# A change to a kernel

A Trainium2 kernel in raw Bass. Each change is traced through the code before it is run; then its result is given, and at the end why.

## The inputs

From the reference program:

~~~python
D_MODEL = 1024
BATCH = 1
SEQ = 256
DEPTH = 1
DEC_BATCH = 8
DEC_SEQ = 4
PAST_LEN = 2048
PAGE_SIZE = 128
H_A = 4
DK_A = 128
DV_A = 128
D_A = H_A * DK_A
DV_TOT_A = H_A * DV_A
HGRN_CHUNK = 64
H_B = 8
HD_B = 64
D_B = H_B * HD_B
LORA_W = 64
LORA_A = 64
LORA_G = 128
RW_START = 2 * D_A + 2 * DV_TOT_A
RW_COLS = 3 * D_B + LORA_W + LORA_A + LORA_G
GATE_START = RW_START + RW_COLS
D_IN = GATE_START + 2 * D_MODEL
N_EXPERTS = 32
TOP_K = 4
D_FF = 1024
SWIGLU_LIMIT = 7.0
SWIGLU_ALPHA = 1.702
MOE_BLOCK = 128
EPS = 1e-6
RWKV_GN_EPS = 64e-5
kernel_name = "hgrn2_rwkv7_gated_moe_decode_step"
_drawn_inputs = setup_inputs
def setup_inputs(seed: int = 0) -> dict:
    key = jax.random.key(seed)
    ks = jax.random.split(key, 32)
    def nrm(k, shape, scale):
        return jax.random.normal(k, shape, jnp.float32) * scale
    return {
        "x_prompt": nrm(ks[0], (BATCH, SEQ, D_MODEL), 1.0),
        "x_sample": nrm(ks[1], (DEC_BATCH, DEC_SEQ, D_MODEL), 1.0),
        "state_hgrn": nrm(ks[2], (DEPTH, DEC_BATCH, H_A, DK_A, DV_A), 0.5),
        "state_rwkv": nrm(ks[3], (DEPTH, DEC_BATCH, H_B, HD_B, HD_B), 0.3),
        "state_shift": nrm(ks[4], (DEPTH, DEC_BATCH, D_MODEL), 1.0),
        "norm1_w": 1.0 + nrm(ks[5], (DEPTH, D_MODEL), 0.02),
        "w_in": nrm(ks[6], (DEPTH, D_MODEL, D_IN), D_MODEL ** -0.5),
        "hgrn_lb_logits": nrm(ks[7], (DEPTH + 1, D_A), 0.5),
        "hgrn_gnorm_w": 1.0 + nrm(ks[8], (DEPTH, DV_A), 0.02),
        "rwkv_mu": jax.random.uniform(ks[9], (DEPTH, RW_COLS), jnp.float32),
        "rwkv_w0": nrm(ks[10], (DEPTH, D_B), 0.5),
        "rwkv_w2": nrm(ks[11], (DEPTH, LORA_W, D_B), 0.5 * LORA_W ** -0.5),
        "rwkv_a0": nrm(ks[12], (DEPTH, D_B), 0.1),
        "rwkv_a2": nrm(ks[13], (DEPTH, LORA_A, D_B), 0.5 * LORA_A ** -0.5),
        "rwkv_g2": nrm(ks[14], (DEPTH, LORA_G, D_B), LORA_G ** -0.5),
        "rwkv_k_k": 0.85 + nrm(ks[15], (DEPTH, D_B), 0.02),
        "rwkv_k_a": 1.0 + nrm(ks[16], (DEPTH, D_B), 0.02),
        "rwkv_r_k": nrm(ks[17], (DEPTH, H_B, HD_B), 0.1),
        "rwkv_ln_w": 1.0 + nrm(ks[18], (DEPTH, D_B), 0.02),
        "rwkv_ln_b": nrm(ks[19], (DEPTH, D_B), 0.02),
        "w_branch_a": nrm(ks[20], (DEPTH, DV_TOT_A, D_MODEL), DV_TOT_A ** -0.5),
        "w_branch_b": nrm(ks[21], (DEPTH, D_B, D_MODEL), D_B ** -0.5),
        "w_out": nrm(ks[22], (DEPTH, D_MODEL, D_MODEL), D_MODEL ** -0.5),
        "norm2_w": 1.0 + nrm(ks[23], (DEPTH, D_MODEL), 0.02),
        "router_w": nrm(ks[24], (DEPTH, D_MODEL, N_EXPERTS), D_MODEL ** -0.5),
        "router_b": nrm(ks[25], (DEPTH, N_EXPERTS), 0.01),
        "expert_w_gu": nrm(ks[26], (DEPTH, N_EXPERTS, D_MODEL, 2 * D_FF), D_MODEL ** -0.5),
        "expert_b_gu": nrm(ks[27], (DEPTH, N_EXPERTS, 2 * D_FF), 0.01),
        "expert_w_down": nrm(ks[28], (DEPTH, N_EXPERTS, D_FF, D_MODEL), D_FF ** -0.5),
        "expert_b_down": nrm(ks[29], (DEPTH, N_EXPERTS, D_MODEL), 0.01),
        "final_norm_w": 1.0 + nrm(ks[30], (D_MODEL,), 0.02),
    }
def setup_inputs(seed=0):
    import zlib
    import numpy as np
    out = dict(_drawn_inputs(seed))
    spreads = {}
    factors = {'rwkv_k_k': 3.53, 'expert_b_gu': 8.0, 'expert_b_down': 8.0, 'final_norm_w': 2.764}
    for name, (base, spread) in spreads.items():
        noise = np.random.default_rng([zlib.crc32(name.encode()), seed]).standard_normal(out[name].shape)
        drawn = base * np.exp(spread * noise) if base else spread * noise
        out[name] = __import__('jax').numpy.asarray(drawn.astype(out[name].dtype))
    for name, factor in factors.items():
        out[name] = (out[name] * factor).astype(out[name].dtype)
    return out
~~~

## The kernel

This version passes the check below. Parts that the changes do not touch are left out, as marked.

~~~python
from contextlib import ExitStack
import concourse.bass as bass
from concourse import mybir
P = 128
F32 = mybir.dt.float32
I32 = mybir.dt.int32
BF16 = mybir.dt.bfloat16
U32 = mybir.dt.uint32
ALU = mybir.AluOpType
ACT = mybir.ActivationFunctionType
AX = mybir.AxisListType
D = 1024
KT = D // P
NP_, NS = 256, 32
NB, TS = 8, 4
NT = NP_ + NS
NX = NT + NB
TILES = [(0, 128), (128, 128), (256, 32)]
HA, DA = 4, 128
HB, DB = 8, 64
DR = HB * DB
C = 32
NC_P = NP_ // C
FM = 4 * NT
NE, TOPK = 32, 4
DFF = 1024
EPS = 1e-6
GN_EPS = 64e-5
LIMIT, ALPHA = 7.0, 1.702
W_SCALE = -0.6065306597126334
SLOTS = 64
OVER = (NT * TOPK) // (SLOTS + 1)
BLOCKS = NE + OVER
TABS = BLOCKS + 2
TW = 7
RING, CH = 12, 2048
RING_MIX = 4
CPC = 256
N_IN = 23
MIX_CHUNKS = N_IN + 4 + 4
ECH = 12
def bcast(ap, shape):
    return ap.to_broadcast(shape)
def layer_kernel(nc, x_prompt, x_sample, state_hgrn, state_rwkv, state_shift, norm1_w, w_in, hgrn_lb_logits,
# ... lines 45 to 49 left out
    with ctx:
        def sb(name, cols, dt=F32, rows=P):
            return ctx.enter_context(nc.sbuf_tensor(name, [rows, cols], dt))
        def sem(name):
            return ctx.enter_context(nc.semaphore(name))
# ... lines 55 to 57 left out
        def take(n):
            a = arena[:, at[0]:at[0] + n]
            at[0] += n
            return a
        ident = take(128)
# ... lines 63 to 66 left out
        before = take(128)
# ... lines 68 to 96 left out
        PL, HR, ZR = scratch[:, 0:5952], scratch[:, 5952:11072], scratch[:, 11072:16384]
# ... lines 98 to 104 left out
        par_rows = scratch[:, 11072 + 3 * D:11072 + 3 * D + 128]
# ... lines 106 to 121 left out
        bank = [ctx.enter_context(nc.psum_tensor(f"bank{i}", [P, 512], F32)) for i in range(8)]
        late = sb("late", 136)
        lt = [0]
        def ltake(n):
            a = late[:, lt[0]:lt[0] + n]
            lt[0] += n
            return a
# ... lines 129 to 133 left out
        ramp = ones64
        ramp_i = fm[11].bitcast(I32)[:, 0:2 * SLOTS]
        rw_sb = fm[9][:, 512:512 + KT * NE]
        tab = fm[11][:, 720:720 + TABS * TW]
        st2 = ltake(96)
        st3 = ltake(24)
        gselc, selc = ltake(2 * TW)[:, :], st3[:, 15:18]
# ... lines 141 to 149 left out
        def rtake(n):
            a = arena[:, rt[0]:rt[0] + n]
            rt[0] += n
            return a
        lg, v8, i8f, gk = rtake(96), rtake(24), rtake(24), rtake(12)
        gsum, Mk, M, Rk = rtake(6), rtake(384), rtake(96), rtake(96)
        dst_e, off_e, dest, Ck = rtake(96), rtake(NE), rtake(12), rtake(NE)
        nov, ovend, ramp64, btf = rtake(NE), rtake(NE), rtake(64), rtake(64)
        wte, pmod = rtake(96), rtake(1)
        qk, inb, sk = (rtake(3 * TABS * TOPK) for _ in range(3))
        le = qk[:, 0:(TABS - NE) * NE]
        wT = fm[1][0:NE, 0:NT]
        bt = ctx.enter_context(nc.sbuf_tensor("block_table", [1, 64], I32))
        nblk = ctx.enter_context(nc.sbuf_tensor("block_count", [1, 2], I32))
        i8 = ctx.enter_context(nc.sbuf_tensor("expert_index", [P, 24], U32))
        braw = arena[:, off_lora:off_lora + 2 * DFF]
        bdn = arena[0:NE, off_lnw:off_lnw + D]
        bgu3 = fm[6][:, 0:DFF].bitcast(BF16)
# ... lines 168 to 172 left out
        sel, gsel = fm[11][:, 0:3 * SLOTS], fm[11][:, 256:256 + 6 * SLOTS]
        ind = fm[11][:, 640:704].bitcast(BF16)
        smp_dram = nc.dram_tensor("smp_dram", [HB, NB, TS, 6, DB], F32, kind="Internal").ap()
        ysm_dram = nc.dram_tensor("ysm_dram", [2, HB, NB, TS, 32], F32, kind="Internal").ap()
        names = {}
        def S(name):
            if name not in names:
                names[name] = sem(name)
            return names[name]
        counts = {}
        def done(ins, name):
            ins.then_inc(S(name), 1)
            counts[name] = counts.get(name, 0) + 1
            return counts[name]
        def done_wait(eng, ins, name):
            eng.wait_ge(S(name), done(ins, name))
# ... lines 189 to 195 left out
        def mix_chunk(n):
            s = n % RING_MIX if n < N_IN + 6 else n - (N_IN + 6) + RING_MIX
            slot = ring[:, s * CH:(s + 1) * CH]
            if n < N_IN:
                return slot.rearrange("p (k c) -> p k c", k=KT), v_in[:, :, starts[n]:starts[n] + CPC]
            n -= N_IN
            src, k0 = [(ba, 0), (ba, 2), (bb, 0), (bb, 2), (wo, 0), (wo, 2), (wo, 4), (wo, 6)][n]
            return slot.rearrange("p (k c) -> p k c", k=2), src[:, k0:k0 + 2, :]
        v_gu = expert_w_gu[0].rearrange("e (k p) c -> e p k c", p=P)
        v_dn = expert_w_down[0].rearrange("e (k p) c -> e p k c", p=P)
        def w_slot(c):
            s = c + RING_MIX if c < KT else c - KT
            return ring[:, s * CH:(s + 1) * CH]
        def w_load(eng, e, c):
            if c < KT:
                eng.dma_start(w_slot(c), v_gu[bass.ds(e, 1), :, c, :].rearrange("e p c -> (e p) c")).then_inc(w_loaded[c], 16)
            else:
                k = 2 * (c - KT)
                eng.dma_start(w_slot(c).rearrange("p (k c) -> p k c", k=2),
                              v_dn[bass.ds(e, 1), :, k:k + 2, :].rearrange("e p k c -> (e p) k c")).then_inc(w_loaded[c], 16)
        def w_wait(c, i):
            mixer = int(c < 2) if c < KT else len(range(c - KT, MIX_CHUNKS - 2, RING_MIX))
            return i * 16 + 16 * (mixer + 1)
        def acc(t, half):
            return bank[2 + 2 * t + half][:, :] if t < 2 else bank[7][NS * half:NS * half + NS, :]
        block = ctx.enter_context(nc.Block())
        def pj_after(n):
            return 2 * (n + 1) if n < 11 else 22 + 3 * (n - 10) if n < 15 else 34 + 2 * (n - 14)
        E_BLOCK = 34
        @block.sync
        def _(sp):
            for t, (o, n) in enumerate(TILES):
                src = x_prompt[0, o:o + n, :] if t < 2 else x_sample.rearrange("b t d -> (b t) d")
                sp.dma_start(xs[0:n, t, :], src).then_inc(S(f"x_loaded{t}"), 16)
            sp.dma_start(xn[NS:NS + NB, 2, :], state_shift[0]).then_inc(S("shift_loaded"), 16)
            sp.dma_start(norm_bc, norm1_w.partition_broadcast(P)).then_inc(S("norm_loaded"), 16)
            for n in list(range(N_IN + 4)) + [N_IN + 6, N_IN + 7, N_IN + 4, N_IN + 5]:
                if n == N_IN + 6:
                    sp.wait_ge(S("oa_done"), 3)
                    for t, (o, rows) in enumerate(TILES):
                        src = x_prompt[0, o:o + rows, :] if t < 2 else x_sample.rearrange("b t d -> (b t) d")
                        sp.dma_start(xr[0:rows, t, :], src).then_inc(S("xr_loaded"), 16)
                    sp.dma_start(norm_bc, norm2_w.partition_broadcast(P)).then_inc(S("norm_loaded"), 16)
                    sp.wait_ge(S("rws_out"), 32)
                if n >= RING_MIX and n < N_IN + 6:
                    m = n - RING_MIX
                    if m < N_IN:
                        sp.wait_ge(S("pj_done"), pj_after(m))
                    else:
                        sp.wait_ge(S("branch"), 8)
                dst, src = mix_chunk(n)
                sp.dma_start(dst, src).then_inc(ring_loaded[n % RING_MIX] if n < N_IN + 6 else w_loaded[n - N_IN - 6], 16)
            sp.wait_ge(S("ob_var"), 3)
            for x in (0, 2, 3):
                sp.dma_start(braw[NE * x:NE * x + NE, :], expert_b_gu[0]).then_inc(S("braw_loaded"), 16)
            sp.wait_ge(S("merged"), 8)
            sp.dma_start(bdn, expert_b_down[0]).then_inc(S("bdn_loaded"), 16)
            sp.wait_ge(S("rwp_out"), 16)
            sp.wait_ge(S("ysm_st"), 32)
            for c in range(2, KT):
# ... lines 256 to 260 left out
            sp.dma_start(norm_bc, final_norm_w.partition_broadcast(P)).then_inc(S("norm_loaded"), 16)
            sp.wait_ge(S("blocks"), 1)
            with sp.Fori(0, sp.value_load(nblk[0:1, 1:2], min_val=NE - 1, max_val=TABS - 2)) as i:
                e = sp.value_load(bt[0:1, bass.ds(i + 1, 1)], min_val=0, max_val=NE - 1)
# ... lines 265 to 267 left out
            for t, (o, rows) in enumerate(TILES):
                sp.wait_ge(S("xn_done"), 6 + t + 1)
                dst = y_prompt[0, o:o + rows, :] if t < 2 else y_sample.rearrange("b t d -> (b t) d")
                sp.dma_start(dst, xr[0:rows, t, :]).then_inc(S("y_out"), 16)
            sp.wait_ge(S("shift_out"), 32)
            sp.wait_ge(S("hgrn_out"), 32)
# ... lines 274 to 277 left out
        def _(pe):
            mm = nc.tensor.matmul
            def chunk_ready(n):
                if n < N_IN + 6:
                    pe.wait_ge(ring_loaded[n % RING_MIX], 16 * (n // RING_MIX + 1))
                else:
                    pe.wait_ge(w_loaded[n - N_IN - 6], 16)
            pe.wait_ge(S("ident"), 1)
            for t, (o, n) in enumerate(TILES):
                pe.wait_ge(S("xn_done"), t + 1)
                if t == 2:
                    pe.wait_ge(S("shift_loaded"), 16)
                rows = n if t < 2 else NS + NB
                for k in range(KT):
                    b = bank[2 * t + k // 4] if t < 2 else bank[4]
                    c = (k % 4) * 128 if t < 2 else k * 40
                    i = nc.tensor.transpose(b[:, c:c + rows], xn[0:rows, t, k * P:(k + 1) * P], ident[0:rows, 0:rows])
                    if k % 4 == 3 and (t < 2 or k == 7):
                        done(i, "xT_done")
            pe.wait_ge(S("par_loaded"), 16 * 9)
            done(nc.tensor.transpose(bank[5][:, 0:42], par_rows[0:42, :], ident[0:42, 0:42]), "par_T")
            xv = xnT.rearrange("p (k t) -> p k t", k=KT)
            def project(k, n, j, cols):
                slot, _ = mix_chunk(n)
                b = bank[k % 4] if k < E_BLOCK else bank[k % 2]
                for kt in range(KT):
                    i = mm(b[:, 0:cols], slot[:, kt, j * P:(j + 1) * P], xv[:, kt, 0:cols], start=(kt == 0), stop=(kt == KT - 1))
                done(i, "pj_done")
            def bank_free(k):
                if k >= E_BLOCK:
                    pe.wait_ge(S("pj_evac"), max(E_BLOCK, k - 1))
                elif k >= 4:
                    pe.wait_ge(S("pj_evac"), k - 3)
            pe.wait_ge(S("xT_evac"), 5)
            for k in range(22):
                n = k // 2
                if k % 2 == 0:
                    chunk_ready(n)
                bank_free(k)
                project(k, n, k % 2, NX if k < 14 else NT)
                if k == 17:
                    pe.wait_ge(S("masks"), 1)
                    pe.wait_ge(S("lora_in"), 1)
                    for q in range(4):
                        if q >= 2:
                            pe.wait_ge(S("lora_evac"), q - 1)
                        mm(bank[4 + q % 2][:, 0:NT], lora[0:64, q * P:(q + 1) * P], waT[0:64, :], start=True, stop=True)
                        done(mm(bank[6 + q % 2][:, 0:NT], lora[64:128, q * P:(q + 1) * P], waT[64:128, :],
                                start=True, stop=True), "lora_done")
                    for q in range(4):
# ... lines 328 to 370 left out
            def f4(a, h, o, n):
                return a[:, h * NT + o:h * NT + o + n]
# ... lines 373 to 445 left out
            AR = arena[:, off3 + 5 * FM:off3 + 7 * FM].rearrange("p (a t) -> p a t", a=2)
# ... lines 447 to 450 left out
            def gate_tile():
                k = gate_k[0]
                if k >= E_BLOCK + 16:
                    return
                gate_k[0] += 1
                n = 15 + (k - E_BLOCK) // 2
                if k % 2 == 0:
                    chunk_ready(n)
                bank_free(k)
                project(k, n, k % 2, NT)
            for u in range(4):
# ... lines 462 to 534 left out
                for c in range(4):
                    r = slice(C * c, C * c + C)
                    for hh in range(4):
                        h, s, hp = 4 * G + hh, 64 * (hh % 2), hh // 2
                        W, TA = wta[r, hh * P:hh * P + 64], wta[r, hh * P + 64:(hh + 1) * P]
# ... lines 540 to 576 left out
            def gated_T(t, src, b):
                rows = TILES[t][1]
                for q in range(4):
                    i = nc.tensor.transpose(b[:, q * P:q * P + rows], src[0:rows, t * 512 + q * P:t * 512 + (q + 1) * P],
                                            ident[0:rows, 0:rows])
                done(i, "gated_T")
# ... lines 583 to 609 left out
            def w_out_tile(t):
                o, rows = TILES[t]
                for kt in range(KT):
                    if t == 0 and kt % 2 == 0:
                        chunk_ready(N_IN + 4 + kt // 2)
                    slot, _ = mix_chunk(N_IN + 4 + kt // 2)
                    if t == 0:
                        pe.wait_ge(S("merged"), kt + 1)
                    for h in range(2):
                        i = mm(acc(t, h), mT[:, kt * NT + o:kt * NT + o + rows], slot[:, kt % 2, h * 512:(h + 1) * 512],
                               start=False, stop=True, skip_group_check=True)
                done(i, "wo_done")
            def x2_T(t):
                rows = TILES[t][1]
                pe.wait_ge(S("xn_done"), 3 + t + 1)
                if t == 1:
                    pe.wait_ge(S("x2T_evac"), 2)
                for k in range(KT):
                    b, c = (bank[k // 4], (k % 4) * P) if t < 2 else (bank[6], k * NS)
                    i = nc.tensor.transpose(b[:, c:c + rows], x2[0:rows, t, k * P:(k + 1) * P], ident[0:rows, 0:rows])
                    if k % 4 == 3 and (t < 2 or k == 7):
                        done(i, "x2T")
# ... lines 632 to 645 left out
            for t, (o, rows) in enumerate(TILES):
                for s in range(t + 1):
                    n = TILES[s][1]
                    i = mm(bank[6][0:rows, t * NE:(t + 1) * NE], (before if s == t else ones)[0:n, 0:rows],
                           M[0:n, s * NE:(s + 1) * NE], start=(s == 0), stop=(s == t))
            for s, (o, n) in enumerate(TILES):
                i = mm(bank[6][:, 3 * NE:4 * NE], ones[0:n, :], M[0:n, s * NE:(s + 1) * NE], start=(s == 0), stop=(s == 2))
            done(i, "ranks")
            def pick():
                for t, (o, rows) in enumerate(TILES):
                    for h in range(2):
                        i = mm(bank[6][64 * h:64 * h + 64, :], sel[0:rows, t * SLOTS:(t + 1) * SLOTS],
                               x2[0:rows, t, h * 512:(h + 1) * 512], start=(t == 0), stop=(t == 2), skip_group_check=True)
                i.then_inc(S("picked"), 1)
            def pick_T():
                for q in range(4):
                    i = nc.tensor.transpose(bank[6][:, q * P:(q + 1) * P], xg[:, q * P:(q + 1) * P], ident)
                i.then_inc(S("picked_T"), 1)
            def lhs_cols(a, kt):
                c = (kt % 4) * P + SLOTS * (kt // 4)
                return a[:, c:c + SLOTS]
            pe.wait_ge(S("weights_ready"), 1)
            for t, (o, rows) in enumerate(TILES):
                i = nc.tensor.transpose(bank[0][0:NE, o:o + rows], wte[0:rows, t * NE:(t + 1) * NE], ident[0:rows, 0:rows])
            done(i, "wT")
            pe.wait_ge(S("bdn_loaded"), 16)
            pe.wait_ge(S("wT_evac"), 1)
            for t, (o, rows) in enumerate(TILES):
                for h in range(2):
                    mm(acc(t, h), wT[:, o:o + rows], bdn[:, h * 512:(h + 1) * 512], start=False, stop=True, skip_group_check=True)
            def add():
                for t, (o, rows) in enumerate(TILES):
                    for h in range(2):
                        ins = mm(acc(t, h), GT[:, o:o + rows], yo[:, h * 512:(h + 1) * 512], start=False, stop=True,
                                 skip_group_check=True)
                ins.then_inc(S("added"), 1)
            pe.wait_ge(S("sel_ready"), 1)
            pick()
            pe.wait_ge(S("xg_evac"), 1)
            pick_T()
            pe.wait_ge(S("bgu3"), 1)
            pairs = pe.value_load(nblk[0:1, 0:1], min_val=NE // 2, max_val=TABS // 2)
            with pe.Fori(0, pairs) as i:
                for x in range(2):
                    pe.wait_ge(S("rows_evac"), i * 2 + x + 1)
                    if x == 1:
                        for t, (o, rows) in enumerate(TILES):
                            ins = nc.tensor.transpose(bank[6][:, o:o + rows], gsel[0:rows, t * P:(t + 1) * P], ident[0:rows, 0:rows])
                        ins.then_inc(S("gt_T"), 1)
                    for c in range(KT):
                        pe.wait_ge(w_loaded[c], i * 32 + (w_wait(c, 0) + 16 * x))
                        if c == 3:
                            if x == 0:
                                pe.wait_ge(S("gsel_ready"), i + 1)
                            for q in (0, 2, 1, 3):
                                mm(bank[q % 2][64 * (q // 2):64 * (q // 2) + 64, :], ind[:, x * SLOTS:(x + 1) * SLOTS],
                                   bgu3[:, q * 512:(q + 1) * 512], start=False, stop=False, skip_group_check=True)
                        for q in (0, 2, 1, 3):
                            if c == 0 and q == 1:
                                pe.wait_ge(S("y_evac"), i * 4 + 2 * x + 2)
                            ins = mm(bank[q % 2][64 * (q // 2):64 * (q // 2) + 64, :], lhs_cols(xT, c),
                                     w_slot(c)[:, q * 512:(q + 1) * 512], start=(c == 0), stop=(c == KT - 1), skip_group_check=True)
                        ins.then_inc(w_used, 1)
                    pe.wait_ge(S("sel_ready"), i * 2 + x + 2)
                    pe.wait_ge(S("gt_evac"), i + 1 + x)
                    pick()
# ... lines 712 to 734 left out
        def _(act):
            def fn(out, in_, f, **kw):
                return nc.scalar.activation(out, in_, f, **kw)
            nc.scalar.preload_act_table_set("natural_log_exp_and_others")
            r = 0
            for a in (rwkv_mu[0], rwkv_w0[0], rwkv_a0[0], rwkv_k_k[0], rwkv_k_a[0], None, hgrn_lb_logits[0], hgrn_lb_logits[1]):
                src = rwkv_r_k[0].rearrange("(q h) n -> q (h n)", q=4) if a is None else a.rearrange("(r p) -> r p", p=P)
                n = src.shape[0]
                act.dma_start(par_rows[r:r + n, :], src).then_inc(S("par_loaded"), 16)
                r += n
            act.dma_start(gn_bc, hgrn_gnorm_w.partition_broadcast(P)).then_inc(S("par_loaded"), 16)
            xv = xnT.rearrange("p (k t) -> p k t", k=KT)
            for t, (o, n) in enumerate(TILES):
# ... lines 748 to 755 left out
            for e in range(5):
# ... lines 757 to 762 left out
                done(i, "xT_evac")
            act.wait_ge(S("par_T"), 1)
            fn(npar, bank[5][:, 0:42], ACT.Copy, scale=-1.0)
            done(fn(par, bank[5][:, 0:42], ACT.Copy), "par")
# ... lines 767 to 780 left out
            def recip(a):
                done_wait(act, fn(a, a, ACT.Ln, bias=ones[0:a.shape[0], 0:1]), "act_step")
                done(fn(a, a, ACT.Exp, scale=-1.0), "recip")
# ... lines 784 to 788 left out
            def evac_qf(k):
                act.wait_ge(S("pj_done"), k + 1)
                b, q = bank[k % 4][:, 0:NT], (k - 14) % 4
                cols = slice(q * NT, (q + 1) * NT)
                if k < 18:
                    fn(fm[10][:, cols], b, ACT.Copy)
                    i = fn(fm[11][:, cols], b, ACT.Exp, scale=-1.0)
                else:
                    i = fn(z0[:, cols], b, ACT.Exp, scale=-1.0)
                done(i, "pj_evac")
            def evac_ig(k):
                act.wait_ge(S("pj_done"), k + 1)
                n, t = 11 + (k - 22) // 3, (k - 22) % 3
                rows, dst = TILES[t][1], (hiT if n < 13 else hgT)
                c = t * 512 + CPC * ((n - 11) % 2)
                done(fn(dst[0:rows, c:c + CPC], bank[k % 4][0:rows, 0:CPC], ACT.Copy), "pj_evac")
# ... lines 805 to 828 left out
            done(fn(wS.rearrange("p (q t) -> p q t", q=4), fm[3].rearrange("p (q t) -> p q t", q=4)[:, :, NP_:NT], ACT.Exp), "rw_exp")
            evac_ig(24)
            act.wait_ge(S("rw_cex"), 1)
            done(fn(fm[3], fm[3], ACT.Exp), "rw_exp")
            done(fn(fm[8], fm[7], ACT.Exp), "rw_exp")
            done(fn(fm[7], fm[7], ACT.Exp, scale=-1.0), "rw_exp")
            for k in range(25, 28):
                evac_ig(k)
            act.wait_ge(S("bonus_done"), 1)
            fn(rkb[:, 0:16], bank[6][:, 0:16], ACT.Copy)
            done(fn(rkb[0:NS, 16:24], bank[6][0:NS, 16:24], ACT.Copy), "bonus_evac")
            for t, (o, rows) in enumerate(TILES):
                act.wait_ge(S("g_done"), t + 1)
                done(fn(gT[0:rows, t * 512:(t + 1) * 512], bank[(4, 5, 7)[t]][0:rows, :], ACT.Copy), "g_evac")
            for a in range(6):
                act.wait_ge(S("smp_T"), a + 1)
                b = bank[(4, 5, 7)[a % 3]]
                if a == 5:
                    fn(vT[0:NS, 1024:1536], b[0:NS, :], ACT.Copy)
                done(fn(stm[0:NS, a * 512:(a + 1) * 512], b[0:NS, :], ACT.Copy), "smp_evac")
            for k in range(28, 34):
                evac_ig(k)
            act.wait_ge(S("hg_f"), 1)
            done(fn(fm[3], z0, ACT.Ln), "hg_log")
            act.wait_ge(S("hg_b"), 1)
            done(fn(fm[11], fm[3], ACT.Exp), "hg_exp")
            done(fn(fm[1], fm[3], ACT.Exp, scale=-1.0), "hg_exp")
            done(fn(fm[0], fm[9], ACT.Exp), "hg_exp")
            act.wait_ge(S("hg_rev"), 1)
            done(fn(fm[9], fm[9], ACT.Exp), "hg_exp")
            for n3, t in enumerate((0, 2, 1)):
                act.wait_ge(S("hg_kT"), n3 + 1)
                rows = TILES[t][1]
                done(fn(ktT[0:rows, :], bank[2][0:rows, :], ACT.Copy), "hg_kT_evac")
                if t == 2:
                    act.wait_ge(S("hg_oT"), 1)
                    done(fn(aT[:, P:2 * P], bank[4][:, 0:P], ACT.Copy), "hg_oT_evac")
                act.wait_ge(S("hg_o"), n3 + 1)
                src = bank[5] if t == 2 else bank[2]
                if n3:
# ... lines 869 to 880 left out
            def gate_evac():
                k = gate_k[0]
                gate_k[0] += 1
                g = k - E_BLOCK
                act.wait_ge(S("pj_done"), k + 1)
                done(fn(gate[g // 4][:, (g % 4) * NT:(g % 4 + 1) * NT], bank[k % 2][:, 0:NT], ACT.Exp, scale=-1.0), "pj_evac")
# ... lines 887 to 900 left out
            def ob_rstd(n3, t):
                r = slice(0, TILES[t][1])
                act.wait_ge(S("ob_var"), n3 + 1)
                done_wait(act, fn(st2[r, 72 + 8 * t:80 + 8 * t], st2[r, 48 + 8 * t:56 + 8 * t], ACT.Ln, scale=1.0 / DB,
                                  bias=epsc[r, 1:2]), "act_step")
                done(fn(st2[r, 72 + 8 * t:80 + 8 * t], st2[r, 72 + 8 * t:80 + 8 * t], ACT.Exp, scale=-0.5), "ob_rstd")
# ... lines 907 to 938 left out
            act.dma_start(rwkv_p[0, 0].rearrange("h v k -> v h k"), PM[0:64, 0:512].rearrange("p (h k) -> p h k", h=HB))\
               .then_inc(S("rwp_out"), 16)
            def evac_T(br, dst):
                for t, (o, rows) in enumerate(TILES):
                    act.wait_ge(S("gated_T"), 3 * br + t + 1)
                    done(fn(dst.rearrange("p (q t) -> p q t", q=4)[:, :, o:o + rows],
                            bank[5 + t].rearrange("p (q t) -> p q t", q=4)[:, :, 0:rows], ACT.Copy), "gated_T_evac")
# ... lines 946 to 965 left out
            def x2_evac(t):
                for k0 in (0, 4) if t < 2 else (0,):
                    act.wait_ge(S("x2T"), 2 * t + k0 // 4 + 1)
                    if t < 2:
                        i = fn(x2v[:, k0:k0 + 4, 128 * t:128 * t + 128], bank[k0 // 4].rearrange("p (k t) -> p k t", k=4), ACT.Copy)
                    else:
                        i = fn(x2v[:, :, NP_:NT], bank[6][:, 0:KT * NS].rearrange("p (k t) -> p k t", k=KT), ACT.Copy)
                    done(i, "x2T_evac")
# ... lines 974 to 980 left out
            done(fn(gk, gk, ACT.Exp), "gk_exp")
            act.wait_ge(S("wT"), 1)
            fn(wT, bank[0][0:NE, 0:NT], ACT.Copy).then_inc(S("wT_evac"), 1)
            act.wait_ge(S("picked"), 1)
            fn(xg, bank[6][:, :], ACT.Copy).then_inc(S("xg_evac"), 1)
            act.wait_ge(S("picked_T"), 1)
            fn(xT, bank[6][:, :], ACT.Copy).then_inc(S("rows_evac"), 1)
            act.wait_ge(S("blocks"), 1)
            pairs = act.value_load(nblk[0:1, 0:1], min_val=NE // 2, max_val=TABS // 2)
            nc.scalar.preload_act_table_set("sigmoid_and_others")
# ... lines 991 to 1000 left out
                    def rows_T():
                        act.wait_ge(S("picked_T"), i * 2 + x + 2)
                        fn(xT, bank[6][:, :], ACT.Copy).then_inc(S("rows_evac"), 1)
# ... lines 1004 to 1015 left out
        def _(dve):
            v = nc.vector
            def step(ins, name="dve_step"):
                done_wait(dve, ins, name)
            def pc(a, c):
                return a[:, c:c + 1]
            def quarter(a, q):
                return a[:, q * NT:(q + 1) * NT]
# ... lines 1024 to 1084 left out
            def chunk_last(a):
                a4 = a.rearrange("p (q t) -> p q t", q=4)
                return (a4[:, :, 0:NP_].rearrange("p q (c j) -> p q c j", j=C)[:, :, :, C - 1],
                        a4[:, :, NP_:NT].rearrange("p q (c j) -> p q c j", j=TS)[:, :, :, TS - 1])
# ... lines 1089 to 1101 left out
            def chunks(a):
                a4 = a.rearrange("p (q t) -> p q t", q=4)
                return (a4[:, :, 0:NP_].rearrange("p q (c j) -> p q c j", j=C),
                        a4[:, :, NP_:NT].rearrange("p q (c j) -> p q c j", j=TS))
# ... lines 1106 to 1129 left out
            def hg_mask(n3, t):
                dve.wait_ge(S("hg_scores"), n3 + 1)
                if t < 2:
                    i = v.tensor_tensor(aT.rearrange("p (h t) -> p h t", h=4), bank[3].rearrange("p (h t) -> p h t", h=4),
                                        bcast(incl.unsqueeze(1), [P, 4, P]), ALU.mult)
                else:
                    i = v.tensor_tensor(aT[0:NS, 0:P].rearrange("p (h t) -> p h t", h=4),
                                        bank[3][0:NS, 0:P].rearrange("p (h t) -> p h t", h=4),
                                        bcast(smask[0:NS, :].unsqueeze(1), [NS, 4, NS]), ALU.mult)
                step(i, "hg_a")
            def hg_states(t):
                if t:
                    dve.wait_ge(S("hg_o"), 1)
                for c in range(4):
                    g = 4 * t + c
                    dve.wait_ge(S("hg_kv"), g + 1)
                    for h in range(HA):
                        a, b = (g % 5) * 512 + h * P, ((g + 1) % 5) * 512 + h * P
                        i = v.scalar_tensor_tensor(out=sH[:, b:b + P], in0=sH[:, a:a + P], scalar=pc(gamH, h * 16 + g),
                                                   in1=bank[4 + c][:, h * P:(h + 1) * P], op0=ALU.mult, op1=ALU.add)
                    step(i, "hg_state")
# ... lines 1151 to 1174 left out
            def heads(a, t, n, h=HB):
                return a[0:n, t * 512:(t + 1) * 512].rearrange("p (h c) -> p h c", h=h)
            def gate_a(t):
                n = TILES[t][1]
                c = slice(t * 512, (t + 1) * 512)
                dve.wait_ge(S("oa_in"), 1)
                step(v.tensor_tensor(hgT[0:n, c], hgT[0:n, c], sgT[0:n, c], ALU.mult))
                step(v.tensor_tensor(heads(hgT, t, n, HA), heads(hgT, t, n, HA), bcast(gn_bc[0:n, :].unsqueeze(1), [n, HA, DA]), ALU.mult))
                for h in range(HA):
                    a = slice(t * 512 + h * DA, t * 512 + (h + 1) * DA)
                    i = v.scalar_tensor_tensor(out=oH[0:n, a], in0=oH[0:n, a], scalar=stat[0:n, 24 + 4 * t + h:25 + 4 * t + h],
                                               in1=hgT[0:n, a], op0=ALU.mult, op1=ALU.mult)
                step(i, "oa_done")
            def center_b(t):
                n = TILES[t][1]
                if t == 2:
                    dve.wait_ge(S("ysm_ld"), 32)
                y = heads(yO, t, n)
                sums, means = st2[0:n, 8 * t:8 * t + 8], st2[0:n, 24 + 8 * t:32 + 8 * t]
                step(v.tensor_reduce(sums, y, AX.X, ALU.add))
                step(v.tensor_scalar(means, sums, 1.0 / DB, None, ALU.mult))
                step(v.tensor_tensor(y, y, bcast(means.unsqueeze(2), [n, HB, DB]), ALU.subtract))
                step(v.tensor_tensor(sqy[0:n, :], yO[0:n, t * 512:(t + 1) * 512], yO[0:n, t * 512:(t + 1) * 512], ALU.mult))
                step(v.tensor_reduce(st2[0:n, 48 + 8 * t:56 + 8 * t], sqy[0:n, :].rearrange("p (h c) -> p h c", h=HB), AX.X, ALU.add),
                     "ob_var")
# ... lines 1200 to 1261 left out
            for n in range(16):
                dve.wait_ge(S("branch"), n + 1)
                dve.wait_ge(S("sgate"), n // 4 + 1)
                dst, sg = mT[:, (n % 8) * NT:(n % 8 + 1) * NT], quarter(gate[n // 4], n % 4)
                if n < 8:
                    step(v.tensor_tensor(dst, bank[n % 2][:, 0:NT], sg, ALU.mult), "br_evac")
                else:
                    step(v.tensor_tensor(btmp, bank[n % 2][:, 0:NT], sg, ALU.mult), "br_evac")
                    step(v.tensor_tensor(dst, dst, btmp, ALU.add), "merged")
            dve.wait_ge(S("norm_loaded"), 32)
            def norm_rows(n, dst):
                for t, (o, rows) in enumerate(TILES):
                    dve.wait_ge(S("rstd"), 3 * n + t + 1)
                    for h in range(2):
                        src = acc(t, h) if t < 2 else res2[0:rows, h * 512:(h + 1) * 512]
                        i = v.scalar_tensor_tensor(out=dst[0:rows, t, h * 512:(h + 1) * 512], in0=src, scalar=st3[0:rows, 12 + t:13 + t],
                                                   in1=norm_bc[0:rows, h * 512:(h + 1) * 512], op0=ALU.mult, op1=ALU.mult)
                    step(i, "xn_done")
            norm_rows(1, x2)
            dve.wait_ge(S("ramp"), 1)
            dve.wait_ge(S("logits"), 1)
            v.tensor_tensor(lg[0:NS, 64:96], bank[1][0:NS, 64:96], rb_bc[0:NS, :], ALU.add)
# ... lines 1284 to 1295 left out
            k4 = [P, 3, TOPK, NE]
            step(v.tensor_tensor(M4, bcast(top.unsqueeze(3), k4), bcast(ramp[:, 0:NE].unsqueeze(1).unsqueeze(1), k4), ALU.is_equal))
            step(v.tensor_reduce(M.rearrange("p (t e) -> p t e", t=3), Mk.rearrange("p (t k e) -> p t e k", t=3, k=TOPK), AX.X, ALU.add),
                 "chosen")
# ... lines 1300 to 1303 left out
            step(v.reciprocal(gsum[:, 3:6], gsum[:, 0:3]))
            step(v.tensor_tensor(gk3, gk3, bcast(gsum[:, 3:6].unsqueeze(2), [P, 3, TOPK]), ALU.mult))
            W4 = sk[:, 0:3 * TOPK * NE].rearrange("p (t k e) -> p t k e", t=3, k=TOPK)
            step(v.tensor_tensor(W4, M4, bcast(gk3.unsqueeze(3), k4), ALU.mult))
            step(v.tensor_reduce(wte.rearrange("p (t e) -> p t e", t=3), W4.rearrange("p t k e -> p t e k"), AX.X, ALU.add), "weights_ready")
            dve.wait_ge(S("ranks"), 1)
            v.tensor_copy(Rk[:, 0:64], bank[6][:, 0:64])
            v.tensor_copy(Rk[0:NS, 64:96], bank[6][0:NS, 64:96])
            step(v.tensor_copy(Ck, bank[6][:, 96:128]))
            step(v.tensor_scalar(nov, Ck, float(SLOTS), None, ALU.is_gt))
            for j in range(2, (NT - 1) // SLOTS + 1):
                step(v.scalar_tensor_tensor(out=nov, in0=Ck, scalar=float(SLOTS * j), in1=nov, op0=ALU.is_gt, op1=ALU.add))
            step(v.tensor_tensor_scan(ovend, ones[:, 0:NE], nov, 0.0, ALU.mult, ALU.add))
            le3, j3 = le.rearrange("p (j e) -> p j e", e=NE), [P, TABS - NE, NE]
            v.tensor_copy(btf[:, 0:NE], ramp[:, 0:NE])
            v.tensor_scalar(Ck[0:1, 0:OVER], ramp[0:1, 0:OVER], 2.0, ovend[0:1, NE - 1:NE], ALU.mult, ALU.is_lt)
            step(v.tensor_tensor(le3, bcast(ovend.unsqueeze(1), j3), bcast(ramp[:, 0:TABS - NE].unsqueeze(2), j3), ALU.is_le))
            step(v.tensor_reduce(btf[:, NE:TABS], le3, AX.X, ALU.add))
            v.tensor_reduce(gsum[0:1, 1:2], Ck[0:1, 0:OVER], AX.X, ALU.add)
            step(v.tensor_scalar(btf[:, 0:TABS], btf[:, 0:TABS], float(NE - 1), None, ALU.min))
            v.tensor_copy(bt[0:1, 0:TABS], btf[0:1, 0:TABS])
            v.tensor_scalar(nblk[0:1, 0:1], gsum[0:1, 1:2], float(NE // 2), None, ALU.add)
            step(v.tensor_scalar(nblk[0:1, 1:2], gsum[0:1, 1:2], 2.0, float(NE - 1), ALU.mult, ALU.add), "blocks")
            step(v.tensor_tensor(off_e, ovend, nov, ALU.subtract))
            step(v.scalar_tensor_tensor(out=off_e, in0=off_e, scalar=float(SLOTS), in1=ramp64[:, 0:NE], op0=ALU.mult, op1=ALU.subtract))
            step(v.tensor_scalar(off_e, off_e, float(SLOTS * (NE - 1)), None, ALU.add))
            d3, r3 = (a.rearrange("p (t e) -> p t e", t=3) for a in (dst_e, Rk))
            e3 = [P, 3, NE]
            step(v.scalar_tensor_tensor(out=d3, in0=r3, scalar=float(SLOTS), in1=bcast(off_e.unsqueeze(1), e3),
                                        op0=ALU.is_ge, op1=ALU.mult))
            step(v.tensor_tensor(d3, d3, r3, ALU.add))
# ... lines 1335 to 1338 left out
            q4, in4, s4 = (a.rearrange("p (t b k) -> p t b k", t=3, b=TABS) for a in (qk, inb, sk))
            tab3 = tab.rearrange("p (b s) -> p s b", s=TW)
            step(v.tensor_tensor(q4, bcast(dest.rearrange("p (t k) -> p t k", t=3).unsqueeze(2), b4),
                                 bcast(ramp64[:, 0:TABS].unsqueeze(1).unsqueeze(3), b4), ALU.subtract))
            step(v.tensor_scalar(inb, qk, 0.0, None, ALU.is_ge))
            step(v.scalar_tensor_tensor(out=inb, in0=qk, scalar=float(SLOTS), in1=inb, op0=ALU.is_lt, op1=ALU.mult))
            step(v.scalar_tensor_tensor(out=sk, in0=qk, scalar=1.0, in1=inb, op0=ALU.add, op1=ALU.mult))
            step(v.tensor_reduce(tab3[:, 0:3, :], s4, AX.X, ALU.add))
            step(v.tensor_scalar(tab3[:, 0:3, :], tab3[:, 0:3, :], -1.0, None, ALU.add))
            step(v.tensor_tensor(s4, in4, bcast(gk3.unsqueeze(2), b4), ALU.mult))
            step(v.tensor_reduce(tab3[:, 3:6, :], s4, AX.X, ALU.add))
            step(v.tensor_scalar(tab3[:, 6, :], btf[:, 0:TABS], pmod, None, ALU.is_equal))
            def onehot(out, c0, w, slots, weights=None):
                for t, (o, rows) in enumerate(TILES):
                    dst, src, s1 = out[0:rows, t * w + c0:t * w + c0 + SLOTS], ramp[0:rows, 0:SLOTS], slots[0:rows, t:t + 1]
                    if weights is None:
                        i = v.tensor_scalar(dst, src, s1, None, ALU.is_equal)
                    else:
                        i = v.tensor_scalar(dst, src, s1, weights[0:rows, t:t + 1], ALU.is_equal, ALU.mult)
                return i
            step(onehot(sel, 0, SLOTS, tab[:, 0:3]), "sel_ready")
            LOOP_STEPS = 7
            with dve.Fori(0, dve.value_load(nblk[0:1, 0:1], min_val=NE // 2, max_val=TABS // 2)) as i:
                v.tensor_copy(gselc, tab[:, bass.ds(i * (2 * TW), 2 * TW)]).then_inc(S("loop_step"), 1)
                dve.wait_ge(S("loop_step"), i * LOOP_STEPS + 1)
                for x in range(2):
                    v.tensor_scalar(ind[:, x * SLOTS:(x + 1) * SLOTS], ones[:, 0:SLOTS],
                                    gselc[:, x * TW + 6:x * TW + 7], None, ALU.mult)
                    ins = onehot(gsel, x * SLOTS, P, gselc[:, x * TW:x * TW + 3], gselc[:, x * TW + 3:x * TW + 6])
                ins.then_inc(S("gsel_ready"), 1)
                dve.wait_ge(S("gsel_ready"), i + 1)
                for x in range(2):
                    dve.wait_ge(S("picked"), i * 2 + x + 1)
                    v.tensor_copy(selc, tab[:, bass.ds(i * (2 * TW) + TW * (x + 1), 3)]).then_inc(S("loop_step"), 1)
                    dve.wait_ge(S("loop_step"), i * LOOP_STEPS + 3 * x + 2)
                    onehot(sel, 0, SLOTS, selc).then_inc(S("sel_ready"), 1)
                    dve.wait_ge(S("sel_ready"), i * 2 + x + 2)
                    dve.wait_ge(w_used, i * (2 * ECH) + (ECH * x + KT))
                    for b in range(2):
                        ins = v.tensor_scalar(glu[:, b * 256:(b + 1) * 256], bank[b][:, 0:512:2], LIMIT, None, ALU.min)
                    ins.then_inc(S("glu_ready"), 1)
                    for b in range(2):
# ... lines 1381 to 1393 left out
        def _(pool):
            g = nc.gpsimd
            def step(ins, name="pool_step"):
                done_wait(pool, ins, name)
# ... lines 1398 to 1416 left out
            step(g.memset(scan_mask, 1.0))
            def sel(out, op, base, pattern, mult, fill):
                return g.affine_select(out=out, in_=out, compare_op=op, fill=fill, base=base, pattern=pattern,
                                       channel_multiplier=mult)
# ... lines 1421 to 1466 left out
            def row_sums(out):
                w = DB // 2
                while w >= 1:
                    o = T3[:, :, 0:w] if w > 1 else out.unsqueeze(2)
                    step(g.tensor_tensor(o, T3[:, :, 0:w], T3[:, :, w:2 * w], ALU.add))
                    w //= 2
            def k_row(t, a):
                c = (t * 6 + a) * DB
                return bcast(vec_s[:, c:c + DB].unsqueeze(1), [P, 32, DB])
            def v_col(a):
                return bcast(a.unsqueeze(2), [P, 32, DB])
# ... lines 1478 to 1508 left out
            step(g.tensor_scalar(ramp64, ramp[:, 0:64], float(SLOTS), None, ALU.mult), "ramp")
# ... lines 1510 to 1521 left out
_INS = ("x_prompt", "x_sample", "state_hgrn", "state_rwkv", "state_shift", "norm1_w", "w_in", "hgrn_lb_logits", "hgrn_gnorm_w",
# ... lines 1523 to 1525 left out
_OUTS = ((1, NP_, D), (NB, TS, D), (1, 1, HA, DA, DA), (1, 1, HB, DB, DB), (1, 1, D), (1, NB, HA, DA, DA), (1, NB, HB, DB, DB),
         (1, NB, D))
def kernel(**inputs):
# ... lines 1529 to 1534 left out
    for name in _INS:
        a = _np.ascontiguousarray(inputs[name])
        arrays[f"in_{name}_dram"] = a
        args.append(nc.dram_tensor(f"in_{name}_dram", a.shape, _mybir.dt.from_np(a.dtype), kind="ExternalInput").ap())
    for i, shape in enumerate(_OUTS):
        args.append(nc.dram_tensor(f"out_{i}_dram", shape, _mybir.dt.float32, kind="ExternalOutput").ap())
# ... lines 1541 to 1544 left out
~~~

## The check

Each version is built for the chip and then run in the instruction-level simulator with its race detector on. The run must end, and the outputs must be finite and agree with the reference within bounds. A version can fail by a data race, a semaphore race, a deadlock, NaN or inf, wrong values, a read of memory that it has not written, or a refusal by the build. The simulator fills memory that was never written with NaN and refuses most reads of bytes that still belong to an earlier tile.

## Change 1, to the kernel above

~~~diff
--- before.py
+++ after.py
@@ -243,6 +243,8 @@
                         sp.wait_ge(S("pj_done"), pj_after(m))
                     else:
                         sp.wait_ge(S("branch"), 8)
+                if n == 1:
+                    sp.wait_ge(S("par_loaded"), 16 * 9)
                 dst, src = mix_chunk(n)
                 sp.dma_start(dst, src).then_inc(ring_loaded[n % RING_MIX] if n < N_IN + 6 else w_loaded[n - N_IN - 6], 16)
             sp.wait_ge(S("ob_var"), 3)
@@ -294,8 +296,6 @@
                     i = nc.tensor.transpose(b[:, c:c + rows], xn[0:rows, t, k * P:(k + 1) * P], ident[0:rows, 0:rows])
                     if k % 4 == 3 and (t < 2 or k == 7):
                         done(i, "xT_done")
-            pe.wait_ge(S("par_loaded"), 16 * 9)
-            done(nc.tensor.transpose(bank[5][:, 0:42], par_rows[0:42, :], ident[0:42, 0:42]), "par_T")
             xv = xnT.rearrange("p (k t) -> p k t", k=KT)
             def project(k, n, j, cols):
                 slot, _ = mix_chunk(n)
@@ -315,6 +315,9 @@
                     chunk_ready(n)
                 bank_free(k)
                 project(k, n, k % 2, NX if k < 14 else NT)
+                if k == 0:
+                    pe.wait_ge(S("par_loaded"), 16 * 9)
+                    done(nc.tensor.transpose(bank[5][:, 0:42], par_rows[0:42, :], ident[0:42, 0:42]), "par_T")
                 if k == 17:
                     pe.wait_ge(S("masks"), 1)
                     pe.wait_ge(S("lora_in"), 1)
@@ -664,13 +667,8 @@
             def lhs_cols(a, kt):
                 c = (kt % 4) * P + SLOTS * (kt // 4)
                 return a[:, c:c + SLOTS]
-            pe.wait_ge(S("weights_ready"), 1)
-            for t, (o, rows) in enumerate(TILES):
-                i = nc.tensor.transpose(bank[0][0:NE, o:o + rows], wte[0:rows, t * NE:(t + 1) * NE], ident[0:rows, 0:rows])
-            done(i, "wT")
-            pe.wait_ge(S("bdn_loaded"), 16)
-            pe.wait_ge(S("wT_evac"), 1)
-            for t, (o, rows) in enumerate(TILES):
+            def b_down(t):
+                o, rows = TILES[t]
                 for h in range(2):
                     mm(acc(t, h), wT[:, o:o + rows], bdn[:, h * 512:(h + 1) * 512], start=False, stop=True, skip_group_check=True)
             def add():
@@ -679,11 +677,21 @@
                         ins = mm(acc(t, h), GT[:, o:o + rows], yo[:, h * 512:(h + 1) * 512], start=False, stop=True,
                                  skip_group_check=True)
                 ins.then_inc(S("added"), 1)
+            pe.wait_ge(S("weights_ready"), 1)
+            for t, (o, rows) in enumerate(TILES):
+                i = nc.tensor.transpose(bank[0][0:NE, o:o + rows], wte[0:rows, t * NE:(t + 1) * NE], ident[0:rows, 0:rows])
+            done(i, "wT")
             pe.wait_ge(S("sel_ready"), 1)
             pick()
+            pe.wait_ge(S("bdn_loaded"), 16)
+            pe.wait_ge(S("wT_evac"), 1)
+            b_down(0)
             pe.wait_ge(S("xg_evac"), 1)
             pick_T()
+            b_down(1)
+            b_down(2)
             pe.wait_ge(S("bgu3"), 1)
+            pe.wait_ge(S("blocks"), 1)
             pairs = pe.value_load(nblk[0:1, 0:1], min_val=NE // 2, max_val=TABS // 2)
             with pe.Fori(0, pairs) as i:
                 for x in range(2):
@@ -694,7 +702,7 @@
                         ins.then_inc(S("gt_T"), 1)
                     for c in range(KT):
                         pe.wait_ge(w_loaded[c], i * 32 + (w_wait(c, 0) + 16 * x))
-                        if c == 3:
+                        if c == 6:
                             if x == 0:
                                 pe.wait_ge(S("gsel_ready"), i + 1)
                             for q in (0, 2, 1, 3):
@@ -846,16 +854,19 @@
                 if a == 5:
                     fn(vT[0:NS, 1024:1536], b[0:NS, :], ACT.Copy)
                 done(fn(stm[0:NS, a * 512:(a + 1) * 512], b[0:NS, :], ACT.Copy), "smp_evac")
-            for k in range(28, 34):
-                evac_ig(k)
             act.wait_ge(S("hg_f"), 1)
             done(fn(fm[3], z0, ACT.Ln), "hg_log")
+            for k in range(28, 30):
+                evac_ig(k)
             act.wait_ge(S("hg_b"), 1)
             done(fn(fm[11], fm[3], ACT.Exp), "hg_exp")
             done(fn(fm[1], fm[3], ACT.Exp, scale=-1.0), "hg_exp")
             done(fn(fm[0], fm[9], ACT.Exp), "hg_exp")
+            evac_ig(30)
             act.wait_ge(S("hg_rev"), 1)
             done(fn(fm[9], fm[9], ACT.Exp), "hg_exp")
+            for k in range(31, 34):
+                evac_ig(k)
             for n3, t in enumerate((0, 2, 1)):
                 act.wait_ge(S("hg_kT"), n3 + 1)
                 rows = TILES[t][1]
@@ -1268,6 +1279,14 @@
                 else:
                     step(v.tensor_tensor(btmp, bank[n % 2][:, 0:NT], sg, ALU.mult), "br_evac")
                     step(v.tensor_tensor(dst, dst, btmp, ALU.add), "merged")
+            def onehot(out, c0, w, slots, weights=None):
+                for t, (o, rows) in enumerate(TILES):
+                    dst, src, s1 = out[0:rows, t * w + c0:t * w + c0 + SLOTS], ramp[0:rows, 0:SLOTS], slots[0:rows, t:t + 1]
+                    if weights is None:
+                        i = v.tensor_scalar(dst, src, s1, None, ALU.is_equal)
+                    else:
+                        i = v.tensor_scalar(dst, src, s1, weights[0:rows, t:t + 1], ALU.is_equal, ALU.mult)
+                return i
             dve.wait_ge(S("norm_loaded"), 32)
             def norm_rows(n, dst):
                 for t, (o, rows) in enumerate(TILES):
@@ -1310,6 +1329,10 @@
             v.tensor_copy(Rk[:, 0:64], bank[6][:, 0:64])
             v.tensor_copy(Rk[0:NS, 64:96], bank[6][0:NS, 64:96])
             step(v.tensor_copy(Ck, bank[6][:, 96:128]))
+            R0, M0 = (a.rearrange("p (t e) -> p t e", t=3)[:, :, 0] for a in (Rk, M))
+            step(v.scalar_tensor_tensor(out=selc, in0=R0, scalar=1.0, in1=M0, op0=ALU.add, op1=ALU.mult))
+            step(v.tensor_scalar(selc, selc, -1.0, None, ALU.add))
+            step(onehot(sel, 0, SLOTS, selc), "sel_ready")
             step(v.tensor_scalar(nov, Ck, float(SLOTS), None, ALU.is_gt))
             for j in range(2, (NT - 1) // SLOTS + 1):
                 step(v.scalar_tensor_tensor(out=nov, in0=Ck, scalar=float(SLOTS * j), in1=nov, op0=ALU.is_gt, op1=ALU.add))
@@ -1348,15 +1371,6 @@
             step(v.tensor_tensor(s4, in4, bcast(gk3.unsqueeze(2), b4), ALU.mult))
             step(v.tensor_reduce(tab3[:, 3:6, :], s4, AX.X, ALU.add))
             step(v.tensor_scalar(tab3[:, 6, :], btf[:, 0:TABS], pmod, None, ALU.is_equal))
-            def onehot(out, c0, w, slots, weights=None):
-                for t, (o, rows) in enumerate(TILES):
-                    dst, src, s1 = out[0:rows, t * w + c0:t * w + c0 + SLOTS], ramp[0:rows, 0:SLOTS], slots[0:rows, t:t + 1]
-                    if weights is None:
-                        i = v.tensor_scalar(dst, src, s1, None, ALU.is_equal)
-                    else:
-                        i = v.tensor_scalar(dst, src, s1, weights[0:rows, t:t + 1], ALU.is_equal, ALU.mult)
-                return i
-            step(onehot(sel, 0, SLOTS, tab[:, 0:3]), "sel_ready")
             LOOP_STEPS = 7
             with dve.Fori(0, dve.value_load(nblk[0:1, 0:1], min_val=NE // 2, max_val=TABS // 2)) as i:
                 v.tensor_copy(gselc, tab[:, bass.ds(i * (2 * TW), 2 * TW)]).then_inc(S("loop_step"), 1)
~~~

### Trace

1. Hunks in order.
   - SP waits `par_loaded` ≥ 144 before chunk 1.
   - The `par_T` transpose (bank 5, `par_rows`) moves from before the projections to after `project(0)`.
   - The `bdn` matmuls become `b_down(t)`, placed around `pick` and `pick_T`; PE gains a wait on `blocks`.
   - The bias matmuls on `ind`/`bgu3` move from c == 3 to c == 6.
   - ACT interleaves `evac_ig(28..33)` (banks 0–3, `hgT`) with the `hg_*` activations.
   - DVE moves `onehot` up and builds the first `sel` from `Rk`, `M` and `selc` before the tables; the old first `sel` goes.

2. SP wait. ACT issues eight row loads plus `gn_bc`, nine DMAs at 16 each, so 144 is the full total and no partial count can meet it. ACT issues them before any wait of its own. Chunk 0 is issued before the new wait. SP therefore proceeds, and no cycle arises.

3. `par_T`. Does PE reach it?
   - `project(0)` needs chunk 0 and `xT_evac` ≥ 5. ACT makes those five evacuations before `act.wait_ge(S("par_T"), 1)`.
   - `bank_free(0)` waits for nothing, so the transpose is reached before any `pj_evac` is required (first at k = 4).
   - The input transposes use banks 0–3 and bank 4, project 0 uses bank 0, and the transpose uses bank 5. Bank 5 is disjoint from the others.
   - Could `par_rows` be overwritten after `pj_done` = 1? ACT is held by `par_T`. The early DVE evacuations are in lines left out (1024–1084), so that side is not shown. No printed writer of those columns runs in the gap.

4. First `sel`, values.
   - The old row came from `tab` column block 0: sum of (q+1)·inb minus 1, where q is `dest` for block 0.
   - Expert 0 with rank r below 64 lies in block 0 at slot r. Rank 64 or more is moved to block 32 or above, since `off_e` contains 64·31 and the test is `is_ge` 64. Ranks are therefore zero-based.
   - New: (R0+1)·M0−1. Chosen with rank 5 gives 5. Not chosen gives −1, which matches no ramp entry. Chosen with rank 70 gives 70, and ramp 0..63 has no match. The one-hot is the same.

5. First `sel`, operands and ordering.
   - `R0` and `M0` are [P,3] views with element step 32, both in SBUF from partition 0; `selc` is [P,3]. This is legal.
   - `Rk` is copied just before `Ck`, whose `step` waits for its completion, and the Vector queue is strict FIFO. `M` was completed under `chosen`.
   - `Rk[32:,64:96]` is not written by these copies. The retained `d3` computation reads the same bytes with no cross-engine wait printed in between, and `onehot` uses only `0:rows`, so the values in those lanes cannot reach `sel`.
   - `selc` is `st3[:,15:18]`; printed norm code uses columns 12–14. The loop rewrites `selc` only after `picked`. Each new operation is a `step`, so the read-after-write chain carries a wait.

6. Bytes under `sel`. `fm[11][:,0:192]` overlaps `ramp_i`. DVE waited `ramp` ≥ 1 before the logits, after the ramp was formed. `tab` is at 720..1076 and `gsel` at 256..639, both outside. What lines 1510–1521 do on Pool is left out.

7. Bank 6. Ranks occupy its columns 0:128. Does the early `pick` overwrite them before DVE reads? All three copies precede the `step` on `Ck`, which precedes `sel_ready` = 1, and PE waits on that. The skill page on PSUM also makes a same-bank access by two engines an error; this wait separates them. The later writer `pick_T` waits `xg_evac`.

8. `sel_ready` count. One increment before the loop, then two per trip. At i = 0, x = 0 PE wants 2; at i = 3, x = 1 it wants 9 = 1+8. One was removed and one added, so the totals stand.

9. `b_down`.
   - ACT order is wT copy, `xg`, `xT`; PE order is wT transpose, `pick`, wait `wT_evac`, `b_down(0)`, wait `xg_evac`, `pick_T`, `b_down(1)`, `b_down(2)`. Every wait is served by an earlier item of the other engine.
   - Accumulators are banks 2–5 and 7, and ACT reads bank 6 meanwhile, so there is no collision.
   - Loop c = 0 writes bank 0, after `wT_evac` was observed.
   - Now `xg` may be written while `b_down(0)` reads `bdn` and `wT`, and `xT` while `b_down(1)` does. This holds only if `xg` and `xT` are disjoint from both; their definitions are in lines left out, so it stays open.

10. `nblk` on PE. The first `sel_ready` no longer implies that `nblk` is written. The added `pe.wait_ge(S("blocks"), 1)` precedes `value_load`. The step that raises it is queued after the write of `nblk[0:1,0:1]` on the same FIFO engine, so the value is present. DVE reaches that step without needing PE after `ranks` on the printed lines.

11. Bias at c == 6.
   - At c = 0 `start=True` has set the bits in both halves of banks 0 and 1, so the later bias adds. c = 7 still follows.
   - Can DVE overwrite `ind` too soon? Before trip i+1 it has waited `w_used` ≥ 24i+20, which is reached after c = 7 of x = 1. For i = 0 that is 20: 12 for x = 0 plus eight. The c = 6 read lies earlier.
   - `gsel_ready` i+1 is raised at the top of the DVE trip, before it needs this trip's `w_used`, so there is no cycle.

12. ACT reordering. Before, ACT drained 28–33 and then waited `hg_f`. Now `hg_f` is waited first.
   - PE can issue projections 28–31 with no more than `pj_evac` = 28, already reached; project 32 needs 29.
   - The question is whether `hg_f` depends on PE work behind project 32, and `hg_b` behind project 34, which needs `pj_evac` ≥ 34. With 28 and 29 drained, PE passes 32 and 33. With 30 drained before `hg_rev`, only k ≥ 34 is still blocked.
   - `hg_f` is formed from `z0`, evacuated at 18–21, so its data does not need 28–33. `hg_b` needs `fm[3]`, the logarithm just produced, and `hg_rev` follows from it.
   - DVE's surrounding program order and the PE lines 328–370 are left out, so a hidden wait cannot be excluded.
   - `evac_ig(30)` reads bank 2, and all six evacuations still precede `hg_kT_evac`, the next ACT use of bank 2. The count passes 29..34 in the same order.
   - `hgT` is filled before its later sigmoid use by ACT itself.

13. Weighing. No printed line yields a failure. Among the places left to unseen lines are a deadlock through `hg_f`/`hg_b` and an alias of `xg` or `xT` with `bdn` or `wT`. The riskiest new access is the early `pick` into bank 6 over the ranks, closed by `step(v.tensor_copy(Ck, bank[6][:, 96:128]))` ahead of `sel_ready`; the `nblk` read is closed by the wait on `blocks`. The forecast is a pass.

Verdict before the run: it passes the check (chance of passing: 80 in 100).

### Result

The version passed the check.

## Why change 1 passed

A near version failed with a data race:

~~~text
RaceCondition: Single-core race (core 0)
READ(block_count) without proper synchronization with prior op WRITE(block_count) which is DVE instruction #383, but this READ is only synchronized with DVE instructions through #370.
Prior Instruction I-3752 : DVE TensorScalarPtr out=[dt.int32@block_count_set:[[2, 1], [1, 1]]] in=[dt.float32@arena_set+10879:[[28392, 1], [1, 1]], 16] op0=AluOpType.add reverse0=False op1=AluOpType.bypass reverse1=False apply_transpose=False is_tensor_scalar_addr=False is_scalar_tensor_tensor=False is_tensor_tensor_scan=False negate_second_output=False 
[cut]
~~~

From that version to this one:

~~~diff
--- before.py
+++ after.py
@@ -244,4 +244,6 @@
                     else:
                         sp.wait_ge(S("branch"), 8)
+                if n == 1:
+                    sp.wait_ge(S("par_loaded"), 16 * 9)
                 dst, src = mix_chunk(n)
                 sp.dma_start(dst, src).then_inc(ring_loaded[n % RING_MIX] if n < N_IN + 6 else w_loaded[n - N_IN - 6], 16)
@@ -295,6 +297,4 @@
                     if k % 4 == 3 and (t < 2 or k == 7):
                         done(i, "xT_done")
-            pe.wait_ge(S("par_loaded"), 16 * 9)
-            done(nc.tensor.transpose(bank[5][:, 0:42], par_rows[0:42, :], ident[0:42, 0:42]), "par_T")
             xv = xnT.rearrange("p (k t) -> p k t", k=KT)
             def project(k, n, j, cols):
@@ -316,4 +316,7 @@
                 bank_free(k)
                 project(k, n, k % 2, NX if k < 14 else NT)
+                if k == 0:
+                    pe.wait_ge(S("par_loaded"), 16 * 9)
+                    done(nc.tensor.transpose(bank[5][:, 0:42], par_rows[0:42, :], ident[0:42, 0:42]), "par_T")
                 if k == 17:
                     pe.wait_ge(S("masks"), 1)
@@ -689,4 +692,5 @@
             b_down(2)
             pe.wait_ge(S("bgu3"), 1)
+            pe.wait_ge(S("blocks"), 1)
             pairs = pe.value_load(nblk[0:1, 0:1], min_val=NE // 2, max_val=TABS // 2)
             with pe.Fori(0, pairs) as i:
~~~

The change moves the first `sel` and its `"sel_ready"` increment ahead of the block tables. In the kernel before it, `onehot(sel, 0, SLOTS, tab[:, 0:3])` came after the write of `nblk` in the Vector program, so PE's wait on `sel_ready` ≥ 1 also covered `pe.value_load(nblk[0:1, 0:1], ...)`. After the move it does not.

The near version lacks `pe.wait_ge(S("blocks"), 1)`. Its message names the pair: a read of `block_count` against DVE instruction #383, an add of 16. That is `v.tensor_scalar(nblk[0:1, 0:1], gsum[0:1, 1:2], float(NE // 2), None, ALU.add)`, with `NE // 2` = 16.

The reader was synchronized only through #370. Counted back from the write, 13 printed Vector compute instructions follow the early one-hot: four for `nov`, then the scan, the `btf` copy, the `Ck` compare, `le3`, two reduces, the min, the `bt` copy and the write. So #370 is likely the last one-hot of the early `sel`.

The added wait closes this. `"blocks"` is incremented by the next Vector instruction after that write. The rule, that the reader must be synchronized with the writing engine's instructions through the write itself, comes from the message. The ordering within the queue rests on the skill page that calls VectorE's queue strict FIFO.

The trace in hindsight. The forecast was right. Step 10 decided it: it saw that the first `sel_ready` no longer covers `nblk`, and closed the read with `pe.wait_ge(S("blocks"), 1)`. Step 13 ranked the early `pick` into bank 6 as the riskiest access and `nblk` second, while the near run broke at `nblk`.

Steps 3, 6, 9 and 12 rested partly on left-out lines: the early evacuations, Pool's part in `fm[11]`, the place of `xg` and `xT`, and the waits around `hg_f` and `hg_b`. The pass settles in the simulator that none of these gave a reported race or a deadlock. It settles nothing about the chip.

To carry over. When a semaphore increment is moved earlier in its engine's program, list every reader that relied on it for other data written before its old place, such as a register load of a loop count, and find a wait that still covers each.
